# A change to a kernel

A Trainium2 kernel in raw Bass. Each change is traced through the code before it is run; then its result is given, and at the end why.

## The inputs

From the reference program:

~~~python
D_MODEL = 1024
BATCH = 1
SEQ = 256
DEPTH = 2
GRID_W = 64
CTX_LEN = 256
N_EVEN = (DEPTH + 1) // 2
N_ODD = DEPTH // 2
N_MOD = 6
FNET_GROUPS = 4
FNET_GROUP_DIM = 128
FNET_WIDTH = FNET_GROUPS * FNET_GROUP_DIM
NA_HEADS = 8
NA_HEAD_DIM = 64
NA_WIDTH = NA_HEADS * NA_HEAD_DIM
NA_KH_MAX = 8
NA_KW = 16
EVEN_IN_WIDTH = FNET_WIDTH + 3 * NA_WIDTH
EVEN_MIX_WIDTH = FNET_WIDTH + NA_WIDTH
GQA_Q_HEADS = 12
GQA_KV_HEADS = 3
GQA_HEAD_DIM = 64
GQA_Q_WIDTH = GQA_Q_HEADS * GQA_HEAD_DIM
GQA_KV_WIDTH = GQA_KV_HEADS * GQA_HEAD_DIM
Q_BLOCK = 128
ROPE_THETA = 10000.0
S5_GROUPS = 16
S5_GROUP_DIM = 16
S5_WIDTH = S5_GROUPS * S5_GROUP_DIM
S5_STATE = 64
S5_DT_MIN = 0.001
S5_DT_MAX = 0.1
ODD_IN_WIDTH = GQA_Q_WIDTH + 2 * GQA_KV_WIDTH + S5_WIDTH
ODD_MIX_WIDTH = GQA_Q_WIDTH + S5_WIDTH
D_FF_DENSE = 2816
N_EXPERTS = 8
TOP_K = 2
D_FF_EXPERT = 3584
EPS = 1e-6
NEG_INF = -1e30
kernel_name = 'hybrid_fourier_natten_gqa_s5_moe_dit'
~~~

The reference program's inputs, by name, type and shape:

~~~text
x: float32 [1, 256, 1024]
c: float32 [1, 1024]
ctx: float32 [1, 256, 1024]
c_ctx: float32 [1024]
ev_mod_w: float32 [1, 1024, 6144]
ev_mod_b: float32 [1, 6144]
ev_norm_mix: float32 [1, 1024]
ev_norm_ffn: float32 [1, 1024]
ev_w_in: float32 [1, 1024, 2048]
ev_q_gain: float32 [1, 64]
ev_k_gain: float32 [1, 64]
ev_rpb: float32 [1, 8, 15, 31]
ev_w_out: float32 [1, 1024, 1024]
ev_ffn_w1: float32 [1, 1024, 2816]
ev_ffn_w3: float32 [1, 1024, 2816]
ev_ffn_w2: float32 [1, 2816, 1024]
od_mod_w: float32 [1, 1024, 6144]
od_mod_b: float32 [1, 6144]
od_norm_mix: float32 [1, 1024]
od_norm_ffn: float32 [1, 1024]
od_w_in: float32 [1, 1024, 1408]
od_q_gain: float32 [1, 64]
od_k_gain: float32 [1, 64]
od_s5_a_re: float32 [1, 2, 16, 64]
od_s5_a_im: float32 [1, 2, 16, 64]
od_s5_log_step: float32 [1, 2, 16]
od_s5_b_re: float32 [1, 2, 16, 64, 16]
od_s5_b_im: float32 [1, 2, 16, 64, 16]
od_s5_c_re: float32 [1, 2, 16, 16, 64]
od_s5_c_im: float32 [1, 2, 16, 16, 64]
od_s5_d: float32 [1, 256]
od_s5_glu_w: float32 [1, 256, 256]
od_s5_glu_b: float32 [1, 256]
od_w_out: float32 [1, 1024, 1024]
od_router_w: float32 [1, 1024, 8]
od_router_b: float32 [1, 8]
od_exp_w1: float32 [1, 8, 1024, 3584]
od_exp_w3: float32 [1, 8, 1024, 3584]
od_exp_w2: float32 [1, 8, 3584, 1024]
~~~

## The kernel

This version passes the check below. Parts that the changes do not touch are left out, as marked.

~~~python
from contextlib import ExitStack
import numpy as np
import concourse.bass as bass
from concourse import mybir
F32 = mybir.dt.float32
F32R = mybir.dt.float32r
I32 = mybir.dt.int32
ALU = mybir.AluOpType
ACT = mybir.ActivationFunctionType
AX = mybir.AxisListType.X
P = 128
D = 1024
DC = D // P
SEQ = CTX = 256
GRID_W = 64
LAT_TILES, TILES = SEQ // P, (SEQ + CTX) // P
TOK = SEQ + CTX
HD = 64
# ... lines 19 to 22 left out
PAIRS = S5_GROUPS // 2
UNITS = 2 * PAIRS
FF = 2816
FC = FF // P
NE, FE = 8, 3584
# ... lines 28 to 52 left out
C_ID, C_REV, C_TRI, C_ONE, C_IOTA, C_MASK, C_COS, C_SIN = 0, 128, 256, 384, 512, 640, 704, 832
C_SEL, C_E16, C_ALL = 960, 962, 978
V_NORM, V_MODB, V_ARE, V_AIM, V_STEP, V_D, V_GLUB = 0, 32, 128, 144, 160, 176, 178
V_HEAD, V_RB, V_RW, V_ALL = 180, 436, 444, 508
# ... lines 57 to 59 left out
CHUNK, TAU = 8, 9
# ... lines 61 to 65 left out
def constants():
# ... lines 67 to 75 left out
    c[:, C_MASK:C_MASK + GRID_W] = np.where((k >= start) & (k < start + NA_KW), 0.0, -1e30)
# ... lines 77 to 96 left out
def build(nc, a, out):
    ctx = ExitStack()
    with ctx:
        def sb(name, shape, dt=F32):
            return ctx.enter_context(nc.sbuf_tensor(name, shape, dt))
        def sem(name):
            return ctx.enter_context(nc.semaphore(name))
        bank = [ctx.enter_context(nc.psum_tensor(f"bank{i}", [P, 512], F32)) for i in range(8)]
# ... lines 105 to 112 left out
        X = sb("X", [P, TILES, D])
        with ExitStack() as mixing:
            def mix(name, shape, dt=F32):
                return mixing.enter_context(nc.sbuf_tensor(name, shape, dt))
            S = mix("S", [P, 6656])
            HT = mix("HT", [P, 4096])
            B = mix("B", [P, FC * TOK])
        with ExitStack() as dense:
            def ffn(name, shape, dt=F32):
                return dense.enter_context(nc.sbuf_tensor(name, shape, dt))
            GF = ffn("GF", [P, 2, D])
# ... lines 124 to 127 left out
        with ExitStack() as moe:
            def exp(name, shape, dt=F32):
                return moe.enter_context(nc.sbuf_tensor(name, shape, dt))
# ... lines 131 to 140 stand in the diff
        mod = [sb(f"mod{i}", [P, 48, 2]) for i in range(2)]
        coef = sb("coef", [P, 4, DC, 2])
        ss = sb("ss", [P, TILES])
# ... lines 144 to 146 left out
        warm = sb("warm", [P, 1])
        rsum = sb("rsum", [P, 4])
        rinv = sb("rinv", [P, 4])
# ... lines 150 to 155 stand in the diff
        xn = B[:, 0:TILES * D].rearrange("p (t d) -> p t d", t=TILES)
        hn = B[:, 0:4 * TOK * 4].rearrange("p (n t c) -> p n t c", n=4, t=TILES)
        oT = B[:, 2048:2048 + DC * TOK].rearrange("p (c t) -> p c t", c=DC)
        G = S[:, 0:2 * D].rearrange("p (s d) -> p s d", s=2)
# ... lines 160 to 166 left out
        bias_raw = B[:, 8192:9216].rearrange("p (b n) -> p b n", b=2)
        prob = S[:, 1024:2560].rearrange("p (b n) -> p b n", b=3)
        pT = S[:, 2560:4608].rearrange("p (b h n) -> p b h n", b=2, h=2)
        s5v = sb("s5v", [P, 32, UNITS])
        flag = sb("flag", [P, 1], I32)
        qn = B[:, 0:1536].rearrange("p (t c) -> p t c", t=2)
        kn = B[:, 1536:3072].rearrange("p (t h b d) -> p t h b d", t=TILES, h=KVH, b=2)
        vn = B[:, 3072:3840].rearrange("p (t c) -> p t c", t=TILES)
        un = B[:, 3840:4864].rearrange("p (t c) -> p t c", t=TILES)
        oTo = B[:, 4864:6912].rearrange("p (c t) -> p c t", c=DC)
        gluw = B[:, 1536:2048].rearrange("p (k n) -> p k n", k=2)
# ... lines 178 to 188 left out
        prod = [S[:, 0:1152], B[:, 9216:10368]]
        rot0 = [B[:, 9216 + 1024 * c:10240 + 1024 * c].rearrange("p (u a) -> p u a", u=UNITS) for c in range(2)]
# ... lines 191 to 194 left out
        W_E = B[:, 6912:11008].rearrange("p (u c s) -> p u c s", u=UNITS, c=2)
        U = X[:, 2:4, :].rearrange("p b n -> p (b n)")[0:SEQ // 4, :].rearrange("p (b n) -> p b n", b=CHUNK)
        U2 = B[0:SEQ // 4, 4864:6912].rearrange("p (g m) -> p g m", g=S5_GROUPS)
# ... lines 198 to 211 left out
        def w_o(u, c, m, rows_):
            at = 576 * (u // 2) + 288 * c + 144 * (u % 2) + 16 * m
            return W_O[rows_, at:at + CHUNK * S5_DIM]
# ... lines 215 to 225 stand in the diff
        cond_landed, vec_landed, cst_landed, x_landed, dft_landed = (
            sem("cond_landed"), sem("vec_landed"), sem("cst_landed"), sem("x_landed"), sem("dft_landed"))
        dve_step, act_step, pool_step = sem("dve_step"), sem("act_step"), sem("pool_step")
        cond_ready, mod_psum, mod_row, mod_turned, mod_ready = (
            sem("cond_ready"), sem("mod_psum"), sem("mod_row"), sem("mod_turned"), sem("mod_ready"))
        coef_ready, square_sum, xn_ready, xn_turned, ht_act, ht_dve = (
            sem("coef_ready"), sem("square_sum"), sem("xn_ready"), sem("xn_turned"), sem("ht_act"), sem("ht_dve"))
        in_psum, in_copied, in_squared, in_summed, in_normed, head_ready = (
            sem("in_psum"), sem("in_copied"), sem("in_squared"), sem("in_summed"), sem("in_normed"), sem("head_ready"))
        qk_turned, qk_act, qk_dve = sem("qk_turned"), sem("qk_act"), sem("qk_dve")
        four_a, four_t, four_b, four_o = sem("four_a"), sem("four_t"), sem("four_b"), sem("four_o")
        bias_landed = [sem("bias0_landed"), sem("bias1_landed")]
        bias_ready, bias_used = sem("bias_ready"), sem("bias_used")
        scores = [sem("scores0"), sem("scores1")]
        row_max, exp_done, prob_ready, prob_turned, pt_ready, o_psum, o_ready = (
            sem("row_max"), sem("exp_done"), sem("prob_ready"), sem("prob_turned"),
            sem("pt_ready"), sem("o_psum"), sem("o_ready"))
        gate_psum, gate_ready = sem("gate_psum"), sem("gate_ready")
        res_psum, res_gated, res_done = sem("res_psum"), sem("res_gated"), sem("res_done")
        ffn_tail = sem("ffn_tail")
        up_silu, g_full, g_hi, g_lo = sem("up_silu"), sem("g_full"), sem("g_hi"), sem("g_lo")
        ht_hi, ht_lo = sem("ht_hi"), sem("ht_lo")
        mean_ready, root_ready = sem("mean_ready"), sem("root_ready")
        s5_rden, s5_raw = sem("s5_rden"), sem("s5_raw")
        prod_saved, rot_saved = [sem("prod0_saved"), sem("prod1_saved")], sem("rot_saved")
        wo_landed, wet_landed, rot_landed, u_saved, u_landed, lag_saved, t_landed = (
            sem("wo_landed"), sem("wet_landed"), sem("rot_landed"), sem("u_saved"), sem("u_landed"),
            sem("lag_saved"), sem("t_landed"))
        pad_ready, lag_psum, lag_ready, we_turned, we_act, we_dve, u_turned, ut_act, ut_dve = (
            sem("pad_ready"), sem("lag_psum"), sem("lag_ready"), sem("we_turned"), sem("we_act"), sem("we_dve"),
            sem("u_turned"), sem("ut_act"), sem("ut_dve"))
        u_act, u_dve = sem("u_act"), sem("u_dve")
        s5_e, s5_e_used, s5_prev, s5_y, y_turned, y5s_ready = (
            sem("s5_e"), sem("s5_e_used"), sem("s5_prev"), sem("s5_y"), sem("y_turned"), sem("y5s_ready"))
        y5_gelu, glu_landed, glu_psum, glu_sig, ssm_ready = (
            sem("y5_gelu"), sem("glu_landed"), sem("glu_psum"), sem("glu_sig"), sem("ssm_ready"))
        logits, top_gap, top_exp, sel_ready, ranks, flag_ready = (
            sem("logits"), sem("top_gap"), sem("top_exp"), sem("sel_ready"), sem("ranks"), sem("flag_ready"))
        pick_ready, pick_turned, gta_act, gta_dve = (
# ... lines 265 to 270 stand in the diff
        e_scatter, e_added, gte_ready = sem("e_scatter"), sem("e_added"), sem("gte_ready")
        final_ready, halves_reused = sem("final_ready"), sem("halves_reused")
        out_done = sem("out_done")
        block = ctx.enter_context(nc.Block())
# ... lines 275 to 307 left out
        def XN(q, t):
            if q == 1:
                return B[:, 6144 + D * t:6144 + D * (t + 1)]
            if q == 2 and t >= 2:
                return B[:, 8704 + D * (t - 2):8704 + D * (t - 1)]
            return xn[:, t, :]
# ... lines 314 to 330 left out
        (R_L, R_EQ, R_L2, R_C, R_O1, R_O2, R_SEL, R_GATE, R_POS, R_POS2, R_T) = range(11)
        @block.sync
        def _(sp):
# ... lines 334 to 367 left out
            for b in range(CHUNK):
                src = bass.AP(scr_lag.tensor, (CHUNK - 1 - b) * S5_DIM,
# ... lines 370 to 374 left out
            def expert_half(e, n, u, wait):
                h = (2 * S_MOE + u) % HALVES
                if wait:
                    sp.wait_ge(unit_done, F_UNITS + E_UNITS * n + u - HALVES + 1)
                    sp.sem_inc(halves_reused, 1)
# ... lines 380 to 403 left out
        def _(pe):
# ... lines 405 to 540 left out
            def gate_row(q, x):
                layer, m, streams = GATES[q]
                s, half = divmod(x, 2)
                k = 2 * sum(GATES[i][2] for i in range(q)) + x
                if k >= 1:
                    pe.wait_ge(gate_ready, k)
# ... lines 547 to 553 left out
            def w_out(slot0, tiles, oTv, r0, gate):
                for b in range(2 * tiles):
                    t, half = divmod(b, 2)
                    if t == 0:
                        wait_slot(pe, slot0 + half)
# ... lines 559 to 569 left out
            def dense_swiglu(r0):
                for u, what in enumerate(F_ORDER):
# ... lines 572 to 588 left out
                    else:
# ... lines 590 to 592 left out
                        if kh == 0:
                            if d == 0 and q:
                                pe.wait_ge(res_gated, r0 + 8 * q - 4)
                            if d == 0 and q == 0:
                                pe.wait_ge(gate_ready, 8)
# ... lines 598 to 668 left out
            def s5_tables():
# ... lines 670 to 678 left out
                for g in range(S5_GROUPS):
                    if g % 8 == 0:
                        pe.wait_ge(u_act if g == 0 else u_dve, 1)
                    mm = pe.transpose(bank[6 + g // 8][:, 64 * (g % 8):64 * (g % 8) + 64], U2[:, g, :], ident[0:64, 0:64])
# ... lines 683 to 713 left out
            def s5_out(q):
# ... lines 715 to 717 left out
                half = slice(64 * (q % 2), 64 * (q % 2) + 64)
                for x in range(5):
                    for j in range(4):
# ... lines 721 to 724 left out
                        else:
                            d, c = divmod(x - 1, 2)
                            u = PAIRS * d + g // 2
                            mm = pe.matmul(o, Sp[half, c, u, :], w_o(u, c, 1 - d, half), start=False, stop=(x == 4))
                if q == 3:
                    mm.then_inc(s5_y, 1)
            def s5_turn():
                pe.wait_ge(y5_gelu, 1)
                for b in range(CHUNK):
                    for h in range(2):
                        mm = pe.matmul(bank[7][64 * h:64 * h + 64, 64 * b:64 * b + 64],
                                       gel[:, 64 * b:64 * b + 64],
                                       ident.rearrange("p (l h a) -> p l h a", l=2, h=2)[:, :, h, :],
# ... lines 738 to 779 left out
            tri, one = cst[:, C_TRI:C_TRI + P], cst[:, C_ONE:C_ONE + P]
            sel = s5v[:, R_SEL, :]
# ... lines 782 to 785 left out
            mm.then_inc(ranks, 1)
            def gather(e, scatters):
                pe.wait_ge(e_added, scatters)
                for h in range(2):
# ... lines 790 to 798 stand in the diff
                pe.wait_ge(heT_lo, W13_SLOTS * n + m + 1)
                for j in range(2):
                    mm = pe.transpose(bank[2 + m % 2][:, j * P:(j + 1) * P], he[:, m % 2, j * P:(j + 1) * P], ident)
                mm.then_inc(e_turned, 1)
            def expert(e, rnd):
                n = e + NE * rnd
                g = F_UNITS + E_UNITS * n
                pe.wait_ge(xe_lo, n + 1 + rnd)
                for u in range(E_UNITS):
# ... lines 808 to 822 left out
                    else:
                        v = u - 2 * W13_SLOTS
                        pe.wait_ge(heT_lo, 2 + W13_SLOTS * n + v + 1)
                        for k in range(2):
                            c = 2 * v + k
                            for h in range(2):
                                for x, (i, j) in enumerate(PASSES):
                                    mm = pe.matmul(bank[4 + h][:, :], heTr[:, i, c, :],
                                                   w[j][:, D * k + 512 * h:D * k + 512 * h + 512],
# ... lines 832 to 839 left out
            def scatter(i, gathers, h):
                if h == 0:
                    pe.wait_ge(gte_ready, i + 1)
                pe.wait_ge(y_lo, 2 * i + h + 1)
                for t in range(2):
# ... lines 845 to 849 left out
                    for j in range(2):
                        mm = pe.matmul(bank[6 + k % 2][:, :], gTe[:, t * P:(t + 1) * P],
                                       yer[:, j, h * 512:(h + 1) * 512], start=(j == 0), stop=(j == 1))
                    mm.then_inc(e_scatter, 1)
            def experts(rnd):
# ... lines 855 to 870 stand in the diff
                pe.wait_ge(gta_dve, 2 * (rnd + 1))
                pe.wait_ge(slot_gates_kept, rnd + 1)
                with pe.Fori(0, NE) as e:
                    expert(e, rnd)
                for h in range(2):
                    scatter(NE + (NE + 1) * rnd, NE + (NE + 1) * rnd, h)
# ... lines 877 to 882 left out
        def _(act):
            act.dma_start(cond, a["cond"]).then_inc(cond_landed, 16)
            act.dma_start(vec[:, :], a["vec"]).then_inc(vec_landed, 16)
            act.dma_start(cst[:, :], a["cst"]).then_inc(cst_landed, 16)
# ... lines 887 to 892 left out
            act.activation(silc, cond.rearrange("p (k s) -> p k s", s=32),
                           ACT.Silu).then_inc(cond_ready, 1)
# ... lines 895 to 914 left out
            def modulate(q):
                layer, sh, sc = NORMS[q][0:3]
                act.wait_ge(coef_ready, q + 1)
                for c in range(0, DC, 2):
# ... lines 919 to 922 left out
                    for s in range(NORMS[q][3] // 2):
                        ins = act.activation(dst[:, s * SEQ:(s + 1) * SEQ], bank[c % 4 + (4 if q == 1 else 0)][:, s * SEQ:(s + 1) * SEQ],
                                             ACT.Identity, bias=mod[layer][:, sh + c, s:s + 1],
                                             scale=coef[:, q, c, s:s + 1])
                    ins.then_inc(ht_act, 1)
                    for cc in (c, c + 1) if q == 1 else ():
                        act.wait_ge(ht_act if cc == c else ht_dve, (DC + cc) // 2 + 1)
                        act.activation(hTr[:, 0, cc, :], hf[:, cc % 4, :], ACT.Copy).then_inc(ht_hi, 1)
            squares(0)
            modulate(0)
            for j in range(16):
                n, t = divmod(j, 4)
                act.wait_ge(in_psum, j + 1)
                if n in (0, 3):
                    act.activation(hn[:, n, t, :], bank[4 + j % 4][:, :], ACT.Copy).then_inc(in_copied, 1)
# ... lines 938 to 942 left out
            for j in range(0, 8, 2):
                act.wait_ge(qk_turned, j + 1)
                act.activation(hT[:, j, :], bank[0][:, :], ACT.Copy).then_inc(qk_act, 1)
            for u in range(8):
# ... lines 947 to 949 left out
                act.activation(T1[:, u % 2, :], bank[4 + u % 2][:, :], ACT.Copy).then_inc(four_t, 1)
            def attention(steps, j0):
                n = len(steps)
                for r in range(n + 1):
# ... lines 954 to 962 left out
                    for h in range(2) if r else ():
# ... lines 964 to 969 left out
                        act.activation(pT[:, k % 2, h, 0:keys], bank[3 + i % 2][:, 0:keys], ACT.Copy).then_inc(pt_ready, 1)
                    if steps is ODD_STEPS:
                        s5_step(r)
            def s5_step(r):
                if r == 8:
                    act.wait_ge(s5_y, 1)
                    for h in range(2):
                        ins = act.activation(gel.rearrange("p (b q h n) -> p h q b n", b=CHUNK, q=2, h=2)[:, h, :, :, :],
                                             bank[6 + h][:, 0:256].rearrange("p (q b n) -> p q b n", q=2, b=CHUNK),
                                             ACT.Gelu_apprx_tanh)
                    ins.then_inc(y5_gelu, 1)
                if r == 9:
                    act.wait_ge(y_turned, 1)
                    for k in range(2):
                        ins = act.activation(y5s[:, k, :].rearrange("p (a b) -> p b a", b=CHUNK),
                                             bank[7][:, :].rearrange("p (b k a) -> p b k a", b=CHUNK, k=2)[:, :, k, :],
                                             ACT.Copy)
                    ins.then_inc(y5s_ready, 1)
                if r == 10:
                    act.wait_ge(glu_psum, 1)
                    for m in range(2):
                        ins = act.activation(y5[:, m, :], bank[6][:, m * SEQ:(m + 1) * SEQ], ACT.Sigmoid,
                                             bias=vec[:, V_GLUB + m:V_GLUB + m + 1])
                    ins.then_inc(glu_sig, 1)
            def gate_row(q, x):
                s, half = divmod(x, 2)
                k = 2 * sum(GATES[i][2] for i in range(q)) + x
                if q and x == 0:
                    act.wait_ge(res_gated, [0, 8, 8 + RES_FFN, 12 + RES_FFN][q])
# ... lines 999 to 1006 stand in the diff
            def split(g, h):
                act.wait_ge(half_landed[h % HALVES], 16 * (h // HALVES + 1))
                if g >= HALVES:
                    act.wait_ge(unit_done, g - HALVES + 1)
                n = unit_width(g)
                act.activation(part(0, h, n), ring[:, h % HALVES, 0:n], ACT.Copy).then_inc(split_hi, 1)
# ... lines 1013 to 1019 left out
            for u, what in enumerate(F_ORDER):
# ... lines 1021 to 1025 left out
                if m == 0:
                    act.wait_ge(unit_done, u + 1)
                    for f in range(2):
                        if n:
                            act.wait_ge(g_full, 2 * n)
                        act.activation(sil[:, f, :], bank[f][:, :], ACT.Silu).then_inc(up_silu, 1)
                else:
                    for f in range(2):
                        act.wait_ge(g_full, 2 * n + f + 1)
                        act.activation(gTr[:, 0, (2 * n + f) % max(FG), :], gf[:, f, :], ACT.Copy).then_inc(g_hi, 1)
                if u < 4:
                    gate_row(1, u)
            act.activation(warm[:, 0:1], cst[:, C_ONE:C_ONE + 1], ACT.Sqrt)
            squares(2)
            modulate(2)
            for i, (n, t) in enumerate(IN_JOBS):
                act.wait_ge(in_psum, 16 + i + 1)
                ps = bank[4 + i % 4]
                if n == 0:
                    act.activation(un[:, t, :], ps[:, 0:256], ACT.Copy).then_inc(in_copied, 1)
# ... lines 1046 to 1050 left out
                if n == 3:
                    act.activation(vn[:, t, :], ps[:, 192:384], ACT.Copy).then_inc(in_copied, 1)
                root(hss[:, 0:w_ // HD])
            for k in range(1, 8, 2):
                act.wait_ge(we_turned, k + 1)
                act.activation(W_E[:, 2 * k:2 * k + 2, :, :].rearrange("p u c s -> p (u c s)"), bank[2 + k % 3][:, :],
                               ACT.Copy).then_inc(we_act, 1)
            act.wait_ge(u_landed, 16)
            act.activation(U2[:, 0:8, :].rearrange("p g (b n) -> p b g n", b=CHUNK),
                           U[:, :, 0:128].rearrange("p b (g n) -> p b g n", g=8), ACT.Copy).then_inc(u_act, 1)
            act.wait_ge(pad_ready, 1)
            for h in range(2):
                act.wait_ge(u_turned, h + 1)
                act.activation(UT[0][:, 8 * h:8 * h + 8, :].rearrange("p g a -> p (g a)"), bank[6 + h][:, :],
                               ACT.Copy).then_inc(ut_act, 1)
            for j in range(8, 14, 2):
                act.wait_ge(qk_turned, j + 1)
                jj = j - 8
                act.activation(HT[:, 512 * jj:512 * jj + 512], bank[0][:, :], ACT.Copy).then_inc(qk_act, 1)
            act.wait_ge(qk_turned, 14)
            act.dma_start(gluw, a["od_s5_glu_w"][0].rearrange("(k p) n -> p k n", p=P)).then_inc(glu_landed, 16)
            def split_unit(n, u):
# ... lines 1073 to 1075 left out
                act.activation(part(0, h), ring[:, h % HALVES, :], ACT.Copy).then_inc(split_hi, 1)
            attention(ODD_STEPS, ATTN_E)
            for x in range(2):
                gate_row(2, x)
            act.wait_ge(ssm_ready, 1)
            split_unit(0, 0)
# ... lines 1082 to 1087 stand in the diff
                gate_row(3, x)
            act.wait_ge(top_gap, 1)
            act.activation(s5v[:, R_T, 4:6], s5v[:, R_T, 2:4], ACT.Exp).then_inc(top_exp, 1)
            def tasks(n, u, rnd):
                g = F_UNITS + E_UNITS * n
# ... lines 1093 to 1099 stand in the diff
                    turned(n, W13_SLOTS - 1)
                if u == 2 * W13_SLOTS + GATHER_AT:
                    gathered(n + rnd + 1)
# ... lines 1103 to 1108 stand in the diff
            def gathered(i):
                act.wait_ge(e_gather, 2 * i + 1)
                for c in range(4):
                    ins = act.activation(xf[:, c, :], bank[6][:, c * P:(c + 1) * P], ACT.Identity,
                                         bias=mod[1][:, M_SH2 + c, 0:1], scale=coef[:, 3, c, 0:1])
                ins.then_inc(xf_act, 1)
                act.wait_ge(xf_act, i + 1)
                act.wait_ge(xf_dve, i + 1)
                act.activation(xer[:, 0, :, :], xf[:, :, :], ACT.Copy).then_inc(xe_hi, 1)
            def turned(n, m):
                act.wait_ge(e_turned, W13_SLOTS * n + m + 1)
                act.activation(heTr[:, 0, 2 * m:2 * m + 2, :], bank[2 + m % 2][:, 0:2 * P]
                               .rearrange("p (c s) -> p c s", c=2), ACT.Copy).then_inc(heT_hi, 1)
            def expert(n, rnd, last):
                act.activation(warm[:, 0:1], cst[:, C_ONE:C_ONE + 1], ACT.Silu)
# ... lines 1124 to 1131 left out
            def experts(rnd):
                if rnd:
                    act.wait_ge(e_scatter, 4 * (NE + 1))
                for g in range(0, 4, 2):
                    act.wait_ge(pick_turned, 4 * rnd + g + 1)
                    act.activation(gTall[:, 2 * g:2 * g + 2, :].rearrange("p e t -> p (e t)"), bank[2 + g][:, :],
                                   ACT.Copy).then_inc(gta_act, 1)
                gathered((NE + 1) * rnd)
                for u in range(AHEAD + 1) if rnd else ():
                    split_unit(NE * rnd, u)
                with act.Fori(0, NE - 1) as e:
                    expert(e + NE * rnd, rnd, False)
                expert(NE - 1 + NE * rnd, rnd, True)
# ... lines 1145 to 1150 left out
        def _(dve):
            steps = [0]
            def step(ins):
                steps[0] += 1
                ins.then_inc(dve_step, 1)
                dve.wait_ge(dve_step, steps[0])
# ... lines 1157 to 1170 left out
            def modulated(layer, lo, hi, norms):
# ... lines 1172 to 1187 left out
                if layer:
                    dve.sem_inc(mod_ready, 1)
            def normed(q):
                tiles = NORMS[q][3]
                dve.wait_ge(square_sum, sum(NORMS[i][3] for i in range(q + 1)))
                rsqrt_mean(rstd[:, 0:tiles], ss[:, 0:tiles], D)
# ... lines 1194 to 1196 left out
            def normed_tile(q, t):
                dve.wait_ge(square_sum, sum(NORMS[i][3] for i in range(q)) + t + 1)
                rsqrt_mean(rstd[:, t:t + 1], ss[:, t:t + 1], D)
                dve.tensor_scalar(XN(q, t), X[:, t, :], rstd[:, t:t + 1], None, ALU.mult).then_inc(xn_ready, 1)
            def modulate(q):
                layer, sh = NORMS[q][0:2]
                for c in range(1, DC, 2):
# ... lines 1204 to 1207 left out
                    for s in range(NORMS[q][3] // 2):
                        ins = dve.tensor_scalar(dst[:, s * SEQ:(s + 1) * SEQ], bank[c % 4 + (4 if q == 1 else 0)][:, s * SEQ:(s + 1) * SEQ],
                                                coef[:, q, c, s:s + 1], mod[layer][:, sh + c, s:s + 1],
                                                ALU.mult, ALU.add)
                    ins.then_inc(ht_dve, 1)
                    for cc in (c - 1, c) if q == 1 else ():
                        dve.wait_ge(ht_hi, cc + 1)
                        dve.tensor_tensor(hTr[:, 1, cc, :], hf[:, cc % 4, :], hTr[:, 0, cc, :].bitcast(F32),
                                          ALU.subtract).then_inc(ht_lo, 1)
            def gated_sum(half_tiles, r0, banks, buf, gate, wait):
                for k, (half, t) in enumerate(half_tiles):
                    r = r0 + k
                    dve.wait_ge(gate_ready, wait + (2 * (t // 2) + half + 1 if buf is tmp else 0))
# ... lines 1221 to 1224 left out
                    dve.tensor_tensor(buf[:, r % 2, :], bank[banks[k]][:, :],
                                      gate[:, t // 2, half * 512:(half + 1) * 512], ALU.mult).then_inc(res_gated, 1)
# ... lines 1227 to 1231 left out
            dve.reciprocal(s5v[:, 1, :], s5v[:, 1, :]).then_inc(s5_rden, 1)
# ... lines 1233 to 1305 left out
            def split(g):
                h, n = 2 * S_FFN + g, unit_width(g)
                dve.wait_ge(split_hi, g + 1)
                dve.tensor_tensor(part(1, h, n), ring[:, h % HALVES, 0:n], part(0, h, n).bitcast(F32),
                                  ALU.subtract).then_inc(split_lo, 1)
# ... lines 1311 to 1323 left out
            for u, what in enumerate(F_ORDER):
                if u + AHEAD < F_UNITS:
                    split(u + AHEAD)
                if what[0] == "up" and what[2] == 1:
# ... lines 1328 to 1334 left out
                    for f in range(2):
                        c = (2 * n + f) % max(FG)
                        dve.wait_ge(g_hi, 2 * n + f + 1)
                        dve.tensor_tensor(gTr[:, 1, c, :], gf[:, f, :], gTr[:, 0, c, :].bitcast(F32),
                                          ALU.subtract).then_inc(g_lo, 1)
# ... lines 1340 to 1379 left out
            for h in range(2):
                zero_lag = lag[:, h, 112:128]
                ins = dve.scalar_tensor_tensor(out=zero_lag, in0=cst[:, C_E16:C_E16 + 16],
                                               scalar=vec[:, V_D + h:V_D + h + 1], in1=zero_lag,
                                               op0=ALU.mult, op1=ALU.add)
            step(ins)
            dve.sem_inc(lag_ready, 1)
# ... lines 1387 to 1390 left out
            def s5_step(r):
                d, x = divmod(r, 6)
                if d < 2:
# ... lines 1394 to 1399 left out
                    if x == 0:
# ... lines 1401 to 1407 left out
                        dve.sem_inc(s5_e_used, 1)
                    if x == 1:
                        dve.tensor_tensor(zz[0][:, of, :], zz[0][:, of, :], t0, ALU.add)
                        step(dve.tensor_tensor(zz[1][:, of, :], zz[1][:, of, :], t1, ALU.subtract))
                    if 1 <= x < 4:
                        for y in ((0, 1, 2), (3, 4, 5), (6, 7))[x - 1]:
                            u = PAIRS * d + y
                            r8 = s5v[:, S_R, u:u + 1].to_broadcast([P, 64])
                            for c in range(2):
                                ins = dve.tensor_tensor_scan(zz[c][:, u, :], r8, zz[c][:, u, :], 0.0, ALU.mult, ALU.add)
                        step(ins)
# ... lines 1419 to 1424 left out
                    if x == 5:
                        o = [Sp[:, c, of, :] if d == 0 else Sp[:, c, of, ::-1] for c in range(2)]
                        dve.tensor_tensor(o[0], b[0], b[1], ALU.subtract)
                        step(dve.tensor_tensor(o[1], b[2], b[3], ALU.add))
                        dve.sem_inc(s5_prev, 1)
# ... lines 1430 to 1433 left out
            def split_unit(n, u):
                h = 2 * S_MOE + u
                dve.wait_ge(split_hi, F_UNITS + E_UNITS * n + u + 1)
                dve.tensor_tensor(part(1, h), ring[:, h % HALVES, :], part(0, h).bitcast(F32),
                                  ALU.subtract).then_inc(split_lo, 1)
            halves2 = [(half, t) for t in range(2) for half in range(2)]
            gated_sum(halves2[:1], 8 + RES_FFN, [3], tmp, G, 8)
            split_unit(0, 0)
            gated_sum(halves2[1:2], 9 + RES_FFN, [4], tmp, G, 8)
            split_unit(0, 1)
            gated_sum(halves2[2:3], 10 + RES_FFN, [5], tmp, G, 8)
            normed_tile(3, 0)
            gated_sum(halves2[3:], 11 + RES_FFN, [6], tmp, G, 8)
            normed_tile(3, 1)
            modulate(3)
            def R(i):
                return s5v[:, i, :].rearrange("p (t e) -> p t e", t=2)
            def wide(x):
                return x.unsqueeze(2).to_broadcast([P, 2, NE])
            top = s5v[:, R_T, :]
            dve.wait_ge(logits, 1)
            step(dve.tensor_tensor(R(R_L), bank[2][:, 0:16].rearrange("p (t e) -> p t e", t=2),
                                   vec[:, V_RB:V_RB + 8].unsqueeze(1).to_broadcast([P, 2, NE]), ALU.add))
            step(dve.tensor_scalar(R(R_C), cst[:, C_IOTA:C_IOTA + 8].unsqueeze(1).to_broadcast([P, 2, NE]),
                                   -1.0, float(NE), ALU.mult, ALU.add))
# ... lines 1459 to 1465 left out
                    step(dve.scalar_tensor_tensor(out=R(R_L2), in0=R(hot), scalar=-3.0e38, in1=R(R_L),
                                                  op0=ALU.mult, op1=ALU.add))
            step(dve.tensor_tensor(R(R_SEL), R(R_O1), R(R_O2), ALU.add))
# ... lines 1469 to 1474 stand in the diff
            step(dve.tensor_tensor(top[:, 6:8], top[:, 0:2], top[:, 4:6], ALU.mult))
            dve.tensor_tensor(R(R_O1), R(R_O1), wide(top[:, 0:2]), ALU.mult)
            step(dve.tensor_tensor(R(R_O2), R(R_O2), wide(top[:, 6:8]), ALU.mult))
            step(dve.tensor_tensor(R(R_GATE), R(R_O1), R(R_O2), ALU.add))
            dve.wait_ge(ranks, 1)
            step(dve.tensor_copy(s5v[:, R_POS, :], bank[3][:, 0:16]))
            step(dve.tensor_scalar(s5v[:, R_POS2, :], bank[3][:, 0:16], -float(P), None, ALU.add))
            step(dve.tensor_reduce(top[:, 14:15], bank[3][:, 16:24], AX, ALU.max))
            dve.tensor_scalar(flag[:, :], top[:, 14:15], float(P), None, ALU.is_gt).then_inc(flag_ready, 1)
            def tasks(n, u, rnd):
                g = F_UNITS + E_UNITS * n
# ... lines 1486 to 1492 stand in the diff
                if u == 2 * W13_SLOTS:
                    turned(n, W13_SLOTS - 1)
                if u == 2 * W13_SLOTS + GATHER_AT:
                    gathered(n + rnd + 1)
                if u == E_UNITS - 1:
                    dve.wait_ge(slot_gate_ready, n + 1)
                    for h in range(2):
                        dve.wait_ge((y_hi0, y_hi1)[h], n + 1)
                        dve.scalar_tensor_tensor(out=yer[:, 1, h * 512:(h + 1) * 512], in0=bank[4 + h][:, :],
                                                 scalar=gate_slot, in1=yer[:, 0, h * 512:(h + 1) * 512].bitcast(F32),
                                                 op0=ALU.mult, op1=ALU.subtract).then_inc(y_lo, 1)
            def turned(n, m):
                dve.wait_ge(heT_hi, W13_SLOTS * n + m + 1)
                o = heTr[:, :, 2 * m:2 * m + 2, :].rearrange("p i c s -> p i (c s)")
                dve.tensor_tensor(o[:, 1], bank[2 + m % 2][:, 0:2 * P], o[:, 0].bitcast(F32),
                                  ALU.subtract).then_inc(heT_lo, 1)
            def gathered(i):
                dve.wait_ge(e_gather, 2 * i + 2)
                for c in range(4, 8):
                    ins = dve.tensor_scalar(xf[:, c, :], bank[7][:, (c - 4) * P:(c - 3) * P], coef[:, 3, c, 0:1],
                                            mod[1][:, M_SH2 + c, 0:1], ALU.mult, ALU.add)
                ins.then_inc(xf_dve, 1)
                dve.wait_ge(xe_hi, i + 1)
                dve.tensor_tensor(xer[:, 1, :, :], xf[:, :, :], xer[:, 0, :, :].bitcast(F32),
                                  ALU.subtract).then_inc(xe_lo, 1)
# ... lines 1518 to 1523 left out
            def expert(n, rnd, last):
# ... lines 1525 to 1530 left out
                    if u in SCATTER_AT:
                        scattered(n + rnd, SCATTER_AT.index(u))
                if not last:
# ... lines 1534 to 1550 stand in the diff
                dve.tensor_copy(gate_all, bank[1][:, 0:NE]).then_inc(slot_gates_kept, 1)
                for g in range(1, 4, 2):
                    dve.wait_ge(pick_turned, 4 * rnd + g + 1)
# ... lines 1554 to 1559 stand in the diff
                    expert(e + NE * rnd, rnd, False)
                expert(NE - 1 + NE * rnd, rnd, True)
                for h in range(2):
                    scattered(NE + (NE + 1) * rnd, h)
            dve.sem_inc(e_gated, 2)
            dve.sem_inc(heT_lo, 2)
            dve.sem_inc(e_added, 1)
            experts(0)
            crowded = dve.value_load(flag[0:1, 0:1], min_val=0, max_val=1)
            with dve.If(crowded > 0):
                experts(1)
# ... lines 1571 to 1577 stand in the diff
        def _(pool):
            steps = [0]
            def step(ins):
                steps[0] += 1
                ins.then_inc(pool_step, 1)
                pool.wait_ge(pool_step, steps[0])
            def residual(half_tiles, r0, buf):
                for k, (half, t) in enumerate(half_tiles):
                    r = r0 + k
                    pool.wait_ge(res_gated, r + 1)
                    x = X[:, t, half * 512:(half + 1) * 512]
                    pool.tensor_tensor(x, x, buf[:, r % 2, :], ALU.add).then_inc(res_done, 1)
            def cmul(o, x, y, t):
# ... lines 1591 to 1594 left out
                pool.tensor_tensor(o[0], t[0], t[1], ALU.subtract)
                step(pool.tensor_tensor(o[1], t[2], t[3], ALU.add))
            def V(i, n=1):
                return s5v[:, i:i + n, :].rearrange("p a u -> p (a u)")
# ... lines 1599 to 1729 left out
            pool.dma_start(scr_rot, B[:, 9216:11264]).then_inc(rot_saved, 16)
# ... lines 1731 to 1735 left out
            for d in range(2):
                for c in range(2):
                    for i in range(2):
                        src = (W_ET[64 * i:64 * i + 64, 2048 * d:2048 * d + 2048]
                               .rearrange("p (k c v s) -> p k c v s", k=4, c=2, v=2)[:, :, c, :, 112 - 112 * d:128 - 112 * d])
                        ins = pool.tensor_copy(pad[64 * i:64 * i + 64, c, PAIRS * d:PAIRS * d + PAIRS, 16 * i:16 * i + 16]
                                               .rearrange("p (k v) n -> p k v n", v=2), src)
            step(ins)
            pool.sem_inc(pad_ready, 1)
            for i, (n, t) in enumerate(IN_JOBS[4:]):
# ... lines 1746 to 1752 left out
                ins = pool.tensor_tensor(v, v, over_heads(vec[:, V_HEAD + hg * HD:V_HEAD + (hg + 1) * HD]), ALU.mult)
                if t < LAT_TILES:
# ... lines 1755 to 1761 left out
                    ins = pool.tensor_tensor(v, v, r, ALU.add)
                if n == 3:
                    step(ins)
                    ins = pool.tensor_copy(kn[:, t, :, 1, :], kn[:, t, :, 0, :])
                ins.then_inc(head_ready, 1)
            residual([(half, t) for t in range(2) for half in range(2)], 8 + RES_FFN, tmp)
            def experts(rnd):
# ... lines 1769 to 1771 left out
                if rnd:
                    pool.wait_ge(e_scatter, 4 * (NE + 1))
                pool.memset(gTe[:, :].bitcast(F32), 0.0).then_inc(gte_ready, 1)
                with pool.Fori(0, NE) as e:
# ... lines 1776 to 1779 left out
                    pool.wait_ge(y_lo, 2 * (n + rnd) + 2)
                    pool.tensor_copy(gate_slot, gate_all[:, bass.ds(e, 1)]).then_inc(slot_gate_ready, 1)
# ... lines 1782 to 1853 left out
~~~

## The check

Each version is built for the chip and then run in the instruction-level simulator with its race detector on. The run must end, and the outputs must be finite and agree with the reference within bounds. A version can fail by a data race, a semaphore race, a deadlock, NaN or inf, wrong values, a read of memory that it has not written, or a refusal by the build. The simulator fills memory that was never written with NaN and refuses most reads of bytes that still belong to an earlier tile.

## Change 1, to the kernel above

~~~diff
--- before.py
+++ after.py
@@ -131,10 +131,15 @@
             heTr = exp("heTr", [P, 2, EC, P], F32R)
             xer = exp("xer", [P, 2, DC, P], F32R)
             he = exp("he", [P, 2, 256])
-            sile = exp("sile", [P, 2, 256])
+            sile0 = exp("sile", [P, 256])
             gTe = exp("gTe", [P, SEQ], F32R)
-            exp("held_xn", [P, 256 + 6400])
+            g2a = exp("g2a", [P, 512])
+            xnlo = exp("xnlo", [P, 2, D], F32R)
+            pickr = exp("pickr", [P, NE + 1, 2, P], F32R)
+            exp("held_turned", [P, 2048])
             yer = exp("yer", [P, 2, D], F32R)
+            xnr = exp("xnr", [P, 2, D], F32R)
+            g2b = exp("g2b", [P, 512])
         sb("held", [P, 6656 + 4096 + FC * TOK])
         cst = sb("cst", [P, C_ALL])
         vec = sb("vec", [P, V_ALL])
@@ -150,6 +155,8 @@
         ident = cst[:, C_ID:C_ID + P]
         rev = cst[:, C_REV:C_REV + P]
         fold = cst[:, C_SEL:C_SEL + 2]
+        G2 = [g2a[:, :], g2b[:, :]]
+        sile = [sile0[:, :], cst[:, C_MASK:C_MASK + 256]]
         cond = rows[:, 8 * D:8 * D + 32 * DC]
         silc = rows[:, 8 * D + 32 * DC:8 * D + 64 * DC].rearrange("p (k s) -> p k s", s=32)
         hT = HT[:, :].rearrange("p (c t) -> p c t", c=DC)
@@ -215,11 +222,9 @@
         def w_et(u, c):
             at = 512 * (u // 2) + 256 * c + 128 * (u % 2)
             return W_ET[:, at:at + 128]
-        pick = B[:, 2048:4352].rearrange("p (t e s) -> p t e s", t=2, e=NE + 1)
         gTall = B[:, 4352:6400].rearrange("p (e t) -> p e t", e=NE)
-        xf = B[:, 8448:9472].rearrange("p (c s) -> p c s", c=DC)
+        xf = B[:, 6400:7424].rearrange("p (c s) -> p c s", c=DC)
         gate_all, gate_slot = s5v[:, 11, 0:NE], rsum[:, 0:1]
-        G2 = B[:, 9472:10496]
         acc = X[:, 2:4, :]
         half_landed = [sem(f"half{i}_landed") for i in range(HALVES)]
         split_hi, split_lo, unit_done = sem("split_hi"), sem("split_lo"), sem("unit_done")
@@ -265,6 +270,7 @@
             sem("pick_ready"), sem("pick_turned"), sem("gta_act"), sem("gta_dve"))
         slot_gates, slot_gates_kept, slot_gate_ready = sem("slot_gates"), sem("slot_gates_kept"), sem("slot_gate_ready")
         y_hi0, y_hi1, y_lo = sem("y_hi0"), sem("y_hi1"), sem("y_lo")
+        xn_hi, xn_lo = sem("xn_hi"), sem("xn_lo")
         e_gather, xf_act, xf_dve, xe_hi, xe_lo, e_silu, e_gated, e_turned, heT_hi, heT_lo = (
             sem("e_gather"), sem("xf_act"), sem("xf_dve"), sem("xe_hi"), sem("xe_lo"), sem("e_silu"),
             sem("e_gated"), sem("e_turned"), sem("heT_hi"), sem("heT_lo"))
@@ -790,9 +796,11 @@
                     for j in range(4):
                         c = 4 * h + j
                         for t in range(2):
-                            mm = pe.matmul(bank[6 + h][:, j * P:(j + 1) * P], xn[:, t, c * P:(c + 1) * P],
-                                           pick[:, t, bass.ds(e, 1), :].rearrange("p o s -> p (o s)"),
-                                           start=(t == 0), stop=(t == 1))
+                            for i in range(2):
+                                x = (xnr, xnlo)[i][:, t, c * P:(c + 1) * P]
+                                mm = pe.matmul(bank[6 + h][:, j * P:(j + 1) * P], x,
+                                               pickr[:, bass.ds(e, 1), t, :].rearrange("p o s -> p (o s)"),
+                                               start=(t == 0 and i == 0), stop=(t == 1 and i == 1))
                     mm.then_inc(e_gather, 1)
             def turn_hidden(n, m):
                 pe.wait_ge(e_gated, 2 + W13_SLOTS * n + m + 1)
@@ -855,16 +863,18 @@
                 pe.wait_ge(pick_ready, rnd + 1)
                 if rnd == 0:
                     pe.wait_ge(gate_ready, 12)
+                    pe.wait_ge(xn_hi, 2)
+                    pe.wait_ge(xn_lo, 2)
                 gather(0, 4 * (NE + 1) * rnd + 1)
                 for g in range(4):
                     for j in range(2):
                         for t in range(2):
                             mm = pe.transpose(bank[2 + g][:, (2 * j + t) * P:(2 * j + t + 1) * P],
-                                              pick[:, t, 2 * g + j, :], ident)
+                                              pickr[:, 2 * g + j, t, :].bitcast(F32), ident)
                     mm.then_inc(pick_turned, 1)
                 for e in range(NE):
                     for t in range(2):
-                        mm = pe.matmul(bank[1][:, e:e + 1], pick[:, t, e, :], s5v[:, R_GATE, 8 * t + e:8 * t + e + 1],
+                        mm = pe.matmul(bank[1][:, e:e + 1], pickr[:, e, t, :].bitcast(F32), s5v[:, R_GATE, 8 * t + e:8 * t + e + 1],
                                        start=(t == 0), stop=(t == 1))
                 mm.then_inc(slot_gates, 1)
                 pe.wait_ge(gta_act, 2 * (rnd + 1))
@@ -999,8 +1009,8 @@
                 if q % 2 == 0 and x == 0:
                     act.wait_ge(prob_turned, 2 * len(EVEN_STEPS) + (2 * len(ODD_STEPS) if q else 0))
                 act.wait_ge(gate_psum, k + 1)
-                g = (G[:, s, :], GF[:, s, :], G[:, s, :], G2)[q]
-                act.activation(g[:, half * 512:(half + 1) * 512], bank[7][:, :], ACT.Copy).then_inc(gate_ready, 1)
+                g = G2[half] if q == 3 else (G, GF, G)[q][:, s, half * 512:(half + 1) * 512]
+                act.activation(g, bank[7][:, :], ACT.Copy).then_inc(gate_ready, 1)
             attention(EVEN_STEPS, 0)
             for x in range(4):
                 gate_row(0, x)
@@ -1082,6 +1092,8 @@
             split_unit(0, 1)
             squares(3)
             modulate(3)
+            for t in range(2):
+                act.activation(xnr[:, t, :], xn[:, t, :], ACT.Copy).then_inc(xn_hi, 1)
             for u in range(2, AHEAD + 1):
                 split_unit(0, u)
             for x in range(2):
@@ -1093,7 +1105,7 @@
                 if u < 2 * W13_SLOTS and u % 2 == 1:
                     m = u // 2
                     act.wait_ge(unit_done, g + u + 1)
-                    act.activation(sile[:, m % 2, :], bank[m % 2][:, 0:256], ACT.Silu).then_inc(e_silu, 1)
+                    act.activation(sile[m % 2], bank[m % 2][:, 0:256], ACT.Silu).then_inc(e_silu, 1)
                     if m >= 1:
                         turned(n, m - 1)
                 if u == 2 * W13_SLOTS:
@@ -1103,6 +1115,7 @@
                 if u == E_UNITS - 1:
                     act.wait_ge(unit_done, g + E_UNITS)
                     act.wait_ge(slot_gate_ready, n + 1)
+                    act.wait_ge(xe_lo, n + rnd + 2)
                     for h in range(2):
                         act.activation(yer[:, 0, h * 512:(h + 1) * 512], bank[4 + h][:, :], ACT.Copy,
                                        scale=gate_slot).then_inc((y_hi0, y_hi1)[h], 1)
@@ -1469,6 +1482,10 @@
             dve.tensor_tensor(top[:, 2:4], top[:, 10:12], top[:, 8:10], ALU.subtract).then_inc(top_gap, 1)
             dve.sem_inc(sel_ready, 1)
             dve.memset(acc[:, :, :], 0.0)
+            for t in range(2):
+                dve.wait_ge(xn_hi, t + 1)
+                dve.tensor_tensor(xnlo[:, t, :], xn[:, t, :], xnr[:, t, :].bitcast(F32),
+                                  ALU.subtract).then_inc(xn_lo, 1)
             dve.wait_ge(top_exp, 1)
             step(dve.tensor_scalar(top[:, 0:2], top[:, 4:6], 1.0, None, ALU.add))
             step(dve.reciprocal(top[:, 0:2], top[:, 0:2]))
@@ -1486,7 +1503,7 @@
                 if u < 2 * W13_SLOTS and u % 2 == 1:
                     m = u // 2
                     dve.wait_ge(e_silu, W13_SLOTS * n + m + 1)
-                    dve.tensor_tensor(he[:, m % 2, :], sile[:, m % 2, :], bank[m % 2][:, 256:512],
+                    dve.tensor_tensor(he[:, m % 2, :], sile[m % 2], bank[m % 2][:, 256:512],
                                       ALU.mult).then_inc(e_gated, 1)
                     if m >= 1:
                         turned(n, m - 1)
@@ -1534,17 +1551,13 @@
                     split_unit(n + 1, AHEAD)
             def experts(rnd):
                 iota, rank = cst[:, C_IOTA:C_IOTA + P], (R_POS, R_POS2)[rnd]
-                if rnd:
-                    dve.sem_inc(y_lo, 2)
                 for e in range(NE):
                     for t in range(2):
                         c = 8 * t + e
-                        ins = dve.tensor_scalar(pick[:, t, e, :], iota, s5v[:, rank, c:c + 1],
+                        ins = dve.tensor_scalar(pickr[:, e, t, :], iota, s5v[:, rank, c:c + 1],
                                                 s5v[:, R_SEL, c:c + 1], ALU.is_equal, ALU.mult)
                 ins.then_inc(pick_ready, 1)
                 if rnd == 0:
-                    dve.memset(yer[:, :, :].bitcast(F32), 0.0).then_inc(y_lo, 2)
-                    dve.memset(pick[:, :, NE, :], 0.0)
                     for u in range(2, AHEAD + 1):
                         split_unit(0, u)
                 dve.wait_ge(slot_gates, rnd + 1)
@@ -1554,6 +1567,8 @@
                     dve.tensor_copy(gTall[:, 2 * g:2 * g + 2, :].rearrange("p e t -> p (e t)"),
                                     bank[2 + g][:, :]).then_inc(gta_dve, 1)
                 gathered((NE + 1) * rnd)
+                dve.wait_ge(xe_lo, (NE + 1) * rnd + 1)
+                dve.memset(yer[:, :, :].bitcast(F32), 0.0).then_inc(y_lo, 2)
                 for u in range(AHEAD + 1) if rnd else ():
                     split_unit(NE * rnd, u)
                 with dve.Fori(0, NE - 1) as e:
@@ -1571,7 +1586,7 @@
             for t in range(2):
                 for h in range(2):
                     x = acc[:, t, h * 512:(h + 1) * 512]
-                    step(dve.tensor_tensor(x, x, G2[:, h * 512:(h + 1) * 512], ALU.mult))
+                    step(dve.tensor_tensor(x, x, G2[h], ALU.mult))
                     o = X[:, t, h * 512:(h + 1) * 512]
                     dve.tensor_tensor(o, o, x, ALU.add).then_inc(final_ready, 1)
         @block.gpsimd
~~~

### Trace

1. The hunks, in order.
- Allocation: `sile` shrinks to 256 columns. `g2a`, `xnlo`, `pickr`, `held_turned`, `xnr`, `g2b` are new, and `held_xn` goes.
- Aliases: `G2` is two halves, and `sile[1]` is `cst[:, 640:896]`.
- `pick` is removed and `xf` moves to `B[:, 6400:7424]`.
- Semaphores `xn_hi`, `xn_lo` are added.
- PE: gather becomes four F32R matmuls per chunk in banks 6 and 7, with new waits. Transposes and slot gates read `pickr` bitcast to F32.
- ACT: gate row 3 writes `G2[half]`, `xnr` is copied, and there is a new `xe_lo` wait before `yer`.
- DVE: `xnlo` is written, `pickr` is written, the NE memset is dropped, the `yer` memset moves, and the final multiply uses `G2[h]`.

2. Layout in floats from the start of S. S is 0:6656, HT 6656:10752, B 10752:22016 (22*512 = 11264). With EC = 28, `heTr` is 0:7168, `xer` to 9216, `he` to 9728, `sile0` to 9984, `gTe` to 10240, `g2a` to 10752, `xnlo` to 12800, `pickr` to 15104, `held_turned` to 17152, `yer` to 19200, `xnr` to 21248, `g2b` to 21760. All of it fits inside `held` (22016). In B terms: `xnlo` = 0:2048, `pickr` = 2048:4352, `held_turned` = 4352:6400 = `gTall`, `yer` = 6400:8448, `xnr` = 8448:10496, `g2b` = 10496:11008.

3. Does `xnlo` destroy `xn`? Each `xnlo[:, t, :]` covers exactly `xn[:, t, :]`, so the subtraction is in place at the same element. Other readers of `xn` are the ACT copy, closed by `dve.wait_ge(xn_hi, t + 1)`, and the PE transposes. DVE's own `modulate(3)` ends with chunk 7, the last transposed, and PE work completes in program order, as the Trainium skill's TensorE page states. Both are finished.

4. Is `xnr` safe to write after ACT's `modulate(3)`? B[8448:10496] held odd-layer tables. ACT has consumed transposes of both normalised tiles. Those need DVE's `normed_tile(3, 1)`, which needs `squares(3)` on the finished residual, so pool and DVE attention work is behind it, as are earlier PE reads. The chain orders it.

5. `xf` (B[6400:7424]) is exactly `yer[:, 0, :]`. Can they collide?
- Round 0 start: `gathered(0)` writes `xf`; DVE makes `xer[1]` and increments `xe_lo` to 1. `dve.wait_ge(xe_lo, 1)` then allows the memset, `y_lo` = 2. ACT's read of `xf` ended before `xe_hi`, which DVE waited on.
- Expert n = 0: `gathered(1)` writes `xf` after `e_gather` 3. Scatter 0 reads `yer`. Gather begins with `pe.wait_ge(e_added, scatters)` and shares banks 6 and 7 with scatter; the exact call is left out, but the start value `4*(NE+1)*rnd+1` fits a count of all earlier scatters.
- Last unit: ACT waits `xe_lo >= n + rnd + 2` = 2, which `gathered(1)` supplies, before writing `yer[0]`. For n = 7 it is 9, supplied by `gathered(8)`. For round 1, n = 8, it is 11: `gathered(10)` gives 11.
DVE's `yer[1]` at 7424:8448 misses `xf` altogether.

6. `y_lo` counts. Round 0 gives 2 + 16 = 18. Scatter i = 9 in round 1 needs 19, and the memset brings 20. The removed `sem_inc(y_lo, 2)` is replaced by that increment. Pool waits 2*(8+1)+2 = 20, also met. Nothing needed for `gathered` itself waits on the `y_lo` increment of the memset behind it: in round 1, gather(0) waits `e_added` 37, which is all of round 0. There is no cycle here.

7. Could `xn_hi` deadlock? DVE waits it after `top_gap` and the `acc` memset. ACT issues both copies before its `top_gap` wait, and DVE's `modulate(3)` is already done. PE waits `xn_lo >= 2` in `experts(0)`, after its ranks. DVE issues these before `top_exp`, so no loop exists.

8. Operand legality and arithmetic. Both matmul operands are F32R, written by ACT and DVE under F32R names. `pickr[:, ds(e,1), t, :]` is [P,1,P], rearranged to [P,P]. Transposes and slot gates are F32 on both sides. Start is only at (t=0, i=0), so four products accumulate. A later chunk's start clears bits in the bank but not data, per the Trainium skill's PSUM page, and earlier chunks are complete. Selectors are 0 or 1, exact in any rounding; high plus low restores `xn` closely.

9. `sile[1]` on `cst[:, 640:896]` covers mask, cosines and part of the sines. C_IOTA ends at 640 and C_SEL starts at 960, so constants still used are spared. Mask and rotary readers are attention and head work, complete before the first expert's Silu. The slice is [P,256], matching `bank[m % 2][:, 0:256]`.

10. `g2a` is HT[3584:4096], where `hT[:, 7, :]` lies. Does gate row 3 overwrite it while the router reads chunk 7? ACT's write follows `act.wait_ge(gate_psum, k + 1)`. If PE issues the logits before gate row 3, the read is over; PE's lines for that are left out, so the order cannot be settled. ACT itself filled its chunks earlier on its own queue; chunk 7 is DVE's.

11. `pickr[:, NE]`: the memset `pick[:, :, NE, :]` is gone and the loop writes e = 0..7 only. PE's loop runs all NE experts, and the size NE + 1 says that the last one gathers slot 8. Slot 8 is B[4096:4352]. Were those bytes ever written? `un` is B[3840:4864], filled by ACT with `un[:, t, :] = ps[:, 0:256]` on all partitions, so they are not NaN fill. They hold finite leftovers. Ordering of that old write before the PE read is through `head_ready`-era work and later chains. The product goes to `xf` and `xer`, and no expert consumes it: round 1 starts with a fresh gather(0). Values stay finite and unused. The remaining exposure is a check that ties bytes to the name that wrote them; yet xn, gTall and B names already live over later allocations.

12. Final multiply: `G2[h]` is [P,512] against x [P,512]. Gate row 3 has two rows, x = 0, 1 with s = 0, so half picks g2a then g2b. Shapes match.

13. Forecast: no certain fault is found. The riskiest accesses are the unwritten selector slot 8, covered by the earlier write of `un` and by the result being discarded, and `g2a` over `hT` chunk 7, whose order rests on left-out PE lines. The `xf`/`yer` sharing is closed by `act.wait_ge(xe_lo, n + rnd + 2)`. A pass is more likely; a refusal for the stale slot is next.

Verdict before the run: it passes the check (chance of passing: 62 in 100).

### Result

The version read memory that it had not written, or went out of bounds.

~~~text
RuntimeError: Attempt to read data for sbuf tensor pickr (id: 27) accessed memory that's potentially conflicting with
  - B (line 116, 
~~~

## Trying a fix

Step 11 found the unwritten slot 8, then wrongly excused it. The message, cut after "(line 116", names `pickr` as the tensor read and `B` as the conflicting name. Line 116 is `B`'s allocation. The repair must write `pickr[:, NE]` under its own name before `pick_ready`.

~~~diff
--- before.py
+++ after.py
@@ -1552,4 +1552,6 @@
             def experts(rnd):
                 iota, rank = cst[:, C_IOTA:C_IOTA + P], (R_POS, R_POS2)[rnd]
+                if rnd == 0:
+                    dve.memset(pickr[:, NE, :, :].bitcast(F32), 0.0)
                 for e in range(NE):
                     for t in range(2):
~~~

The memset fills the 256 columns that the selector loop skips, and the DVE issues it ahead of the instruction that increments `pick_ready`, for which the PE waits before any gather. Round 1 rewrites only slots 0 to 7, so the zeros stay. No count or space total changes. The stopped run may have hidden a later fault, such as the sharing of `xf` with `yer` or `g2a` over `hT`; a pass is still the likelier end. Chance of passing: 80 in 100.

The patched version passed the check.

The run confirms that zeroing slot 8 ends the refusal; the patched version was not run on a chip. The patch cures the fault that the check reports. It puts back, for `pickr`, the zeroing of the spare slot that the change deleted, and takes back no other printed part of the change. Two claims need correcting: line 116 is the `return mixing.enter_context(...)` inside `mix`, through which `B` is allocated, and "before `pick_ready`" is not required. Directly after it also serves, as PE's later `gta_dve` wait covers it.

## Why change 1 failed

The deciding rule is the check's own: most reads, this matmul's among them, may not touch bytes that still belong to an earlier tile. Before the change, `pick` was a view of `B`, so reader and earlier writers shared one name, and `dve.memset(pick[:, :, NE, :], 0.0)` also filled the slot.

PE likely reaches the spare slot while the last expert of a round runs, since DVE's `gathered(n + rnd + 1)` expects gather 8 when n = 7; the gather call itself is left out.

On a chip. The stray product would reach only `xf` and `xer`. No expert consumes it, because round 1 starts with a fresh `gather(0)`. By the code, only the checker objects.

The trace in hindsight. Step 11 reached the exact place and then closed it wrongly, taking "finite leftovers" as enough. That answers the NaN question but not the ownership rule.

Its support, that `xn` and `gTall` already live over later allocations, does not carry over. Those views are written and read through the same tensor `B`, whereas slot 8 was written through `B` and read through `pickr`.

The removed memset, the size `NE + 1` and the new `exp("pickr", ...)` together pointed to this before the run. Step 13 repeated the error by calling the slot "covered by the earlier write of `un`".

The concern of step 10 about `g2a` is not named in the printed part of the message, and the patched version passes with the same layout.

To carry over. When a view of an old buffer becomes a tensor of its own, check that every slot read, spare look-ahead slots included, has a write under the new name before the read. For most reads, an old finite value under another name does not satisfy this check, even if the result is discarded.
